# A change to a kernel

A Trainium2 kernel in Tile for eight cores. Each change is traced through the code before it is run; then its result is given, and at the end why.

## The inputs

From the reference program:

~~~python
D_MODEL = 1024
BATCH = 1
SEQ = 1024
DEPTH = 1
N_BRANCH = 4
MIX = D_MODEL // 4
ML_HEADS = 4
ML_DH = MIX // ML_HEADS
ML_CHUNK = 64
GLA_HEADS = 4
GLA_DH = MIX // GLA_HEADS
GLA_RANK = 16
GLA_TAU = 16.0
GLA_CHUNK = 16
CONF_WIDTH = 31
SC_WIDTH = 3
FFN_WIDTH = 3
FFN_HIDDEN = ((8 * D_MODEL // 3 + 255) // 256) * 256
EPS = 1e-6
IN_SPLITS = (
    ("ml_q", MIX), ("ml_k", MIX), ("ml_v", MIX), ("ml_o", MIX),
    ("ml_i", ML_HEADS), ("ml_f", ML_HEADS),
    ("gla_q", MIX), ("gla_k", MIX), ("gla_v", MIX), ("gla_r", MIX), ("gla_a", GLA_RANK),
    ("conf", 2 * MIX),
    ("sc", 3 * MIX),
    ("gate", N_BRANCH * D_MODEL),
)
IN_WIDTH = sum(w for _, w in IN_SPLITS)
kernel_name = "hybrid_gated_mlstm_gla_conformer_shortconv_block"
_drawn_inputs = setup_float32
def setup_float32(seed: int = 0) -> dict:
    key = jax.random.key(0)
    keys = list(jax.random.split(key, 40))
    def nrm(shape, scale):
        return jax.random.normal(keys.pop(), shape, jnp.float32) * scale
    L = DEPTH
    D = D_MODEL
    return {
        "x": nrm((BATCH, SEQ, D), 1.0),
        "c": nrm((BATCH, D), 1.0),
        "ada_w": nrm((L, D, 6 * D), 0.5 * D ** -0.5),
        "ada_b": nrm((L, 6 * D), 0.02),
        "tm_pre_g": 1.0 + nrm((L, D), 0.05),
        "tm_post_g": 1.0 + nrm((L, D), 0.05),
        "cm_pre_g": 1.0 + nrm((L, D), 0.05),
        "cm_post_g": 1.0 + nrm((L, D), 0.05),
        "w_in": nrm((L, D, IN_WIDTH), D ** -0.5),
        "ml_i_bias": nrm((L, ML_HEADS), 0.1),
        "ml_f_bias": 3.0 + nrm((L, ML_HEADS), 0.5),
        "ml_norm_g": 1.0 + nrm((L, MIX), 0.05),
        "w_ml_out": nrm((L, MIX, D), MIX ** -0.5),
        "gla_w_a2": nrm((L, GLA_RANK, MIX), GLA_RANK ** -0.5),
        "gla_a_bias": nrm((L, MIX), 0.1),
        "gla_norm_g": 1.0 + nrm((L, MIX), 0.05),
        "w_gla_out": nrm((L, MIX, D), MIX ** -0.5),
        "conf_dw_w": nrm((L, CONF_WIDTH, MIX), CONF_WIDTH ** -0.5),
        "conf_dw_b": nrm((L, MIX), 0.02),
        "conf_ln_g": 1.0 + nrm((L, MIX), 0.05),
        "conf_ln_b": nrm((L, MIX), 0.02),
        "w_conf_out": nrm((L, MIX, D), MIX ** -0.5),
        "conf_out_b": nrm((L, D), 0.02),
        "sc_dw_w": nrm((L, SC_WIDTH, MIX), SC_WIDTH ** -0.5),
        "w_sc_out": nrm((L, MIX, D), MIX ** -0.5),
        "merge_gate_b": nrm((L, N_BRANCH * D), 0.02),
        "w_o": nrm((L, D, D), D ** -0.5),
        "ffn_w_up": nrm((L, D, 2 * FFN_HIDDEN), D ** -0.5),
        "ffn_dw_w": nrm((L, FFN_WIDTH, 2 * FFN_HIDDEN), FFN_WIDTH ** -0.5),
        "ffn_w_down": nrm((L, FFN_HIDDEN, D), FFN_HIDDEN ** -0.5),
    }
def setup_float32(seed=0):
    import zlib
    import numpy as np
    out = dict(_drawn_inputs(seed))
    spreads = {}
    factors = {'tm_post_g': 3.828,
     'cm_pre_g': 2.903,
     'cm_post_g': 3.894,
     'ml_i_bias': 64.0,
     'ml_norm_g': 8.0,
     'gla_a_bias': 8.0,
     'gla_norm_g': 8.0,
     'conf_dw_b': 8.0,
     'conf_ln_g': 8.0,
     'conf_ln_b': 40.845,
     'conf_out_b': 29.215,
     'merge_gate_b': 8.0}
    for name, (base, spread) in spreads.items():
        noise = np.random.default_rng([zlib.crc32(name.encode()), seed]).standard_normal(out[name].shape)
        drawn = base * np.exp(spread * noise) if base else spread * noise
        out[name] = __import__('jax').numpy.asarray(drawn.astype(out[name].dtype))
    for name, factor in factors.items():
        out[name] = (out[name] * factor).astype(out[name].dtype)
    return out
def setup_inputs():
    return {k: jnp.asarray(v).astype(jnp.bfloat16) for k, v in setup_float32(0).items()}
~~~

## The kernel

This version passes the check below. Parts that the changes do not touch are left out, as marked.

~~~python
import numpy as np
import ml_dtypes
import concourse.bass as bass
import concourse.tile as tile
from concourse import mybir
from concourse import replica_groups as rgm
from concourse.libnrt import PhysicalAddress
BF = mybir.dt.bfloat16
F = mybir.dt.float32
I16 = mybir.dt.int16
A = mybir.ActivationFunctionType
O = mybir.AluOpType
X = mybir.AxisListType.X
ds = bass.ds
G8 = [list(range(8))]
EPS = 1e-6
NEG = -1e30
HW = 352
def input_shard_spec():
    return {
        "x": (None, ("core_a", "core_b", "hbm"), None),
        "c": (None, ("core_a", "core_b", "hbm")),
        "ada_w": (None, ("core_a", "core_b", "hbm"), None),
    }
# ... lines 25 to 45 left out
def kernel(tc, ins, outs):
    nc = tc.nc
    V, S, P, T = nc.vector, nc.scalar, nc.gpsimd, nc.tensor
# ... lines 49 to 54 left out
    with tc.sbuf_pool(name="sb", bufs=1) as sb, tc.psum_pool(name="ps", bufs=1) as ps:
        def psum(shape, dt, tag, bufs, name):
            return ps.tile(shape, dt, tag=tag, bufs=bufs, name=name)
        def mm(shape, name, dt=F):
            return psum(shape, dt, "mm", 4, name)
        def sm(shape, name, dt=F):
            return psum(shape, dt, "sm", 4, name)
        def t_(shape, dt, name, **k):
            return sb.tile(shape, dt, name=name, **k)
        live = []
        cap_now = [3.3]
        def ld(out, in_, cost=0.0, q=None, cap=None):
            cap = cap or cap_now[0]
            d = (q or nc.sync).dma_start(out=out, in_=in_)
            if cost:
                tot = 0.0
                for prev, c_ in reversed(live):
                    tot += c_
                    if tot >= cap:
                        tc.add_manual_dep(d.ins, prev.ins.name,
                                          mybir.DependencyInfo(mybir.DependencyClass.Sync, mybir.DependencyReason.DATA),
                                          reason="bounded DMA backlog")
                        break
                live.append((d, cost))
            return d
        def v128(name):
            return ins[name][0, :].rearrange("(r c) -> r c", c=128)
# ... lines 82 to 88 left out
        wg = [t_([128, 8, 128], BF, f"wg{b}") for b in range(4)]
        x_own = t_([128, 1024], BF, "x_own")
# ... lines 91 to 110 left out
        cob = t_([128, 1024], BF, "cob")
        ada_r = t_([128, 4096], BF, "ada_r", tag="w_up_s")
        ident, ones, negm = cb[:, 0, :], cb[:, 1, :], cb[:, 2, :]
        ndexp, ones4, d4 = cf[:, 0:512], cf[:, 512:640], cf[:, 640:644]
        oneh, ngm, nj0 = co[:, 0:8], co[:, 8:16], co[:, 16:24]
        def load_w1(j, cap=None):
            for k in (0, 4):
                ld(w1[j][:, k:k + 4], w_in[:, k:k + 4, ds(offs[j], 128)], 0.75, cap=cap)
        def load_wg(b):
            for k in (0, 4):
                ld(wg[b][:, k:k + 4], w_in[:, k:k + 4, ds(pid * 128 + 3352 + 1024 * b, 128)], 0.75)
        def row(r0, n, src, q=None):
            ld(R3[r0:r0 + n, :], src, q=q)
        ld(R1[0:6, :], ins["sc_dw_w"][0, :, :].rearrange("k (r c) -> (k r) c", c=128))
# ... lines 125 to 137 left out
        for r0, nm in ((34, "gla_norm_g"), (40, "conf_ln_g"), (42, "conf_ln_b")):
            row(r0, 2, v128(nm), q=P)
        on1 = t_([128, 128], F, "on1")
        epsh = t_([128, 8], F, "epsh")
# ... lines 142 to 156 left out
        keep = tc.keep_in_program_order
        keep(S.preload_act_table_set("natural_log_exp_and_others"))
        def a2a(dst, src, pat="R p S f -> S p R f"):
            with tc.collective(replica_groups=G8, shared_outs=[dst], sems=1) as cc:
                inc = cc.remote_dma_broadcast_einops(dst, src, remote_sem=cc.sems[0], rearrange=pat)
                cc.wait_inc(cc.sems[0], inc, acquire=[dst])
        def ag(dst, src):
            with tc.collective(replica_groups=G8, shared_outs=[dst], sems=1) as cc:
                inc = cc.remote_dma_broadcast_einops(dst, src, remote_sem=cc.sems[0], repeat="R p f -> S p R f")
                cc.wait_inc(cc.sems[0], inc, acquire=[dst])
        ET = mybir.EngineType
        with tc.manual_schedule(engines={ET.PE, ET.Activation, ET.DVE, ET.Pool}):
# ... lines 169 to 192 left out
            def mod_mm(w, n, name):
                pm = sm([128, 32], "pm" + name)
                for i in range(n):
                    T.matmul(pm[:, i:i + 1], w[:, 128 * i:128 * i + 128], cs[:], start=True, stop=True)
                mine = t_([128, n], F, "mm" + name)
                V.tensor_copy(mine[:], pm[:, 0:n])
                ev = t_([128, 8, n], F, "me" + name)
                res = t_([128, n], F, "mr" + name)
                def fin(bias):
                    V.tensor_reduce(out=res[:], in_=ev[:].rearrange("p r i -> p i r"), axis=X, op=O.add)
                    V.tensor_tensor(out=res[:], in0=res[:], in1=bias, op=O.add)
                return res, ev, mine, fin
            px = [mm([128, 4, 128], "px", BF) for _ in range(2)]
            def px_tr(i):
                for k in range(4):
                    T.transpose(px[i][:, k, :], xs[:, 512 * i + 128 * k:512 * i + 128 * k + 128], ident)
# ... lines 209 to 212 left out
            def to_cols(R, n, name):
                v = t_([128, n], F, name)
                pv = sm([128, n], "pv", BF)
                T.transpose(pv[:], R[0:n, :], ident[0:n, 0:n])
                V.tensor_copy(v[:], pv[:])
                return v
# ... lines 219 to 225 left out
            with tc.collective(replica_groups=G8, shared_outs=[ev_t[:]] + dsts, sems=5) as cc:
                incs = [cc.remote_dma_broadcast_einops(ev_t[:], mine_t[:], remote_sem=cc.sems[4], repeat="R p f -> S p R f")]
                for c in range(4):
# ... lines 229 to 234 left out
                    incs.append(cc.remote_dma_broadcast_einops(dsts[c], src, remote_sem=cc.sems[c], repeat="R p f -> S p R f"))
                cc.wait_inc(cc.sems[4], incs[0], acquire=[ev_t[:]])
                for c in range(4):
                    cc.wait_inc(cc.sems[c], incs[c + 1], acquire=[dsts[c]])
            row(38, 2, v128("conf_dw_b"))
            row(32, 2, v128("ml_norm_g"))
# ... lines 241 to 278 left out
            def diag(eng, i0):
                eng.tensor_tensor(out=dg[:, i0:i0 + 4, :], in0=ident.unsqueeze(1).to_broadcast([128, 4, 128]),
                                  in1=cw[:, i0:i0 + 4].unsqueeze(2).to_broadcast([128, 4, 128]), op=O.mult)
            for i0 in range(0, 28, 4):
                diag(P, i0)
            def modulate(k):
                o = hT[:, k // 2, :, k % 2, :]
                V.tensor_scalar(out=o, in0=o, scalar1=G1[:, k:k + 1], scalar2=SH1[:, k:k + 1], op0=O.mult, op1=O.add)
# ... lines 287 to 296 left out
            for i, nm in enumerate(("w_sc_out", "w_conf_out", "w_gla_out", "w_ml_out")):
# ... lines 298 to 300 left out
                wouts.append(w)
            w_sc, w_conf, w_gla, w_ml = wouts
            w_o = t_([128, 8, 1024], BF, "w_o_s")
            for k in range(8):
                ld(w_o[:, k], ins["w_o"][0, 128 * k:128 * k + 128, :], 0.8)
                if k < 6:
                    g, j = k // 3, k % 3
                    n = 128 if j < 2 else 96
                    ld(R2[9 * g + 3 * j:9 * g + 3 * j + 3, 0:n], ins["ffn_dw_w"][0, :, :][:, ds(pid * HW + 2816 * g + 128 * j, n)])
            dn_d = ins["ffn_w_down"][0, :, :].rearrange("(s r) d -> r s d", r=HW)
            w_dn = []
            def load_dn(j, tag):
                r0, r1 = ((0, 128), (128, 256), (256, 352))[j]
                w = t_([128, 8, 1024], BF, f"w_dn{j}", tag=tag)
                for s4 in range(8):
                    ld(w[0:r1 - r0, s4], dn_d[r0:r1, s4, :], 0.8)
                w_dn.append(w)
            def proj(w, h, name, k0=0, k1=8, p_=None):
                p_ = p_ or mm([128, 512], name)
                for kt in range(k0, k1):
                    T.matmul(toks(p_), w[:, kt, :], hT[:, kt // 2, 4 * h:4 * h + 4, kt % 2, :], start=kt == 0, stop=kt == 7)
                return p_
            def toks(p_):
                return p_[:].rearrange("p (s t) -> p s t", s=4)
            gs = [t_([128, 8, 128], BF, f"gs{i}") for i in range(4)]
            gr = [t_([128, 8, 128], BF, f"gr{i}") for i in range(4)]
            def gate(b, h):
                return proj(wg[b], h, "p2")
            def gate_fin(b, h, p2):
                S.activation(gs[b][:, 4 * h:4 * h + 4, :], toks(p2), A.Tanh, scale=0.5, bias=hv[:, b:b + 1])
            def a2a_many(pairs):
                with tc.collective(replica_groups=G8, shared_outs=[d[:] for d, _, _ in pairs], sems=len(pairs)) as cc:
                    incs = []
                    for i, (d, s_, kind) in enumerate(pairs):
                        kw = {"rearrange": "R p S f -> S p R f"} if kind else {"repeat": "R p f -> S p R f"}
                        incs.append(cc.remote_dma_broadcast_einops(d[:], s_[:], remote_sem=cc.sems[i], **kw))
                    for i, (d, _, _) in enumerate(pairs):
                        cc.wait_inc(cc.sems[i], incs[i], acquire=[d[:]])
            prow = sm([128, 128], "prow")
            for kt in range(8):
                T.matmul(prow[0:80, :], wsm[:, kt, :], hTo[:, kt, :], start=kt == 0, stop=kt == 7)
            rows = t_([4, 9, 128], F, "rows", tag="prod")
            ifb32 = t_([36, 2], F, "ifb32")
# ... lines 344 to 349 left out
            pAB = [mm([128, 512], "p1") for _ in range(4)]
            def ab_step(k0, k1, js=(0, 1)):
                for kt in range(k0, k1):
                    if 0 in js and kt in (2, 3):
                        modulate(kt)
                    for i in [2 * j + h for j in js for h in range(2)]:
                        proj(w1[i // 2], i % 2, "p1", kt, kt + 1, pAB[i])
# ... lines 357 to 422 left out
            def decay(i):
                n = 32 * (i + 1)
                V.tensor_tensor(out=D3[:, :, o3[i]:o3[i] + n], in0=bg[:, :, n - 1:n].to_broadcast([128, 2, n]), in1=bg[:, :, 0:n], op=O.subtract)
# ... lines 426 to 432 left out
            PW = t_([128, 4, 128], BF, "PW")
# ... lines 434 to 461 left out
            V.tensor_tensor(out=kB[:, :, 192:320], in0=k_g, in1=EkB[:, :, 192:320], op=O.mult)
            V.tensor_tensor(out=D1[:], in0=bg4, in1=bg4[:, :, :, 15:16].to_broadcast([128, 2, 4, 32]), op=O.subtract)
            V.tensor_tensor(out=D2[:], in0=bg4[:, :, 1:4, :], in1=bg4[:, :, 0:3, 31:32].to_broadcast([128, 2, 3, 32]), op=O.subtract)
            for i in (2, 1, 0):
                decay(i)
            S.activation(EqA[:], D1[:].rearrange("p a i s -> p a (i s)"), A.Exp, scale=1.0 / 16)
            S.activation(EkA[:], D1[:].rearrange("p a i s -> p a (i s)"), A.Exp, scale=-1.0 / 16)
            payb = pay[:].bitcast(BF)
            pm_ = payb[:, 0:130].rearrange("p (a e) -> p a e", a=2)
            pg_ = payb[:, 130:258].rearrange("p (a e) -> p a e", a=2)
            S.activation(sC[:, 4:8, 32:160], toks(p21), A.Copy)
            S.activation(sC[:, 5:8, 0:32], toks(p21)[:, 0:3, 96:128], A.Copy)
            p30 = proj(wg[3], 0, "p2", 0, 4)
            pSt = sm([128, 2, 130], "pSt")
            for a in range(2):
                T.matmul(pSt[:, a, :], ktm[:, 128 * a:128 * a + 128], vw[:, 2 * a:2 * a + 2, :], start=True, stop=True)
            V.tensor_copy(pm_[0:64], pSt[0:64, :, 0:65])
            V.tensor_copy(pm_[64:128], pSt[64:128, :, 65:130])
            pTg = sm([128, 4, 128], "pTg", BF)
            for i in range(2):
                T.transpose(pTg[:, i, :], rB[:, 4 + i, :], ident)
            for a in range(2):
                T.transpose(pTg[:, 2 + a, :], kB[:, a, 192:320], ident)
            kdt = t_([128, 2, 128], BF, "kdt")
            V.tensor_copy(kdt[:], pTg[:, 2:4, :])
            V.tensor_copy(vtg[:], pTg[:, 0:2, :].rearrange("p a c -> p (a c)"))
            proj(wg[3], 0, "p2", 4, 8, p30)
            pSg = sm([128, 2, 128], "pSg")
            for a in range(2):
                T.matmul(pSg[:, a, :], kdt[:, a, :], vtg[:, 128 * a:128 * a + 128], start=True, stop=True)
            V.tensor_copy(pg_[0:64], pSg[0:64, :, 0:64])
            S.activation(pg_[64:128], pSg[64:128, :, 64:128], A.Copy)
            st = t_([128, 8, 140], F, "st", tag="la")
            a2a_many([(rC, sC, 1), (st, pay, 0)])
            stb = st[:].rearrange("p j c -> p (j c)").bitcast(BF).rearrange("p (j c) -> p j c", j=8)
            S.activation(EkB[:, :, 0:192], D3[:, :, 0:192], A.Exp, scale=1.0 / 16)
            S.activation(EqB[:], D2[:].rearrange("p a i s -> p a (i s)"), A.Exp, scale=1.0 / 16)
            S.activation(EqI[:], bg[:], A.Exp, scale=1.0 / 16)
            keep(S.preload_act_table_set("exp_and_others"))
            for i0 in range(28, 56, 4):
                diag(P, i0)
            diag(V, 56)
            diag(V, 60)
            diag(V, 64)
            p31 = gate(3, 1)
            mod_r, ev_r, mine_r, fin_r = mod_mm(ada_r, 32, "r")
            w_up = t_([128, 8, 2, HW], BF, "w_up_s")
            up_d = ins["ffn_w_up"][0, :, :].rearrange("(k p) c -> p k c", p=128)
            for g in range(2):
                for k in range(0, 8, 2):
                    ld(w_up[:, k:k + 2, g, :], up_d[:, k:k + 2, ds(pid * HW + 2816 * g, HW)], 0.55)
            gate_fin(3, 0, p30)
            gate_fin(3, 1, p31)
            V.tensor_scalar(out=qzg[0:64, :, 0, :], in0=rB[0:64, 0:2, :], scalar1=0.125, scalar2=None, op0=O.mult)
            V.tensor_scalar(out=qzg[64:128, :, 1, :], in0=rB[64:128, 0:2, :], scalar1=0.125, scalar2=None, op0=O.mult)
            a2a_many([(gr[3], gs[3], 1), (ev_r, mine_r, 0)])
            pQ = sm([128, 2, 2, 128], "pQ")
            for a in range(2):
                T.matmul(pQ[:, a], rA[:, 2 + a, :], qzm[:, a], start=True, stop=True)
            pS2 = sm([128, 8], "pS2")
            T.matmul(pS2[:, 0:4], bl, d4, start=True, stop=True)
            T.matmul(pS2[:, 4:8], ml_, d4, start=True, stop=True)
            colv = t_([128, 8], F, "colv")
            S.activation(colv[:], pS2[:], A.Copy)
            ATm = t_([128, 4, 128], BF, "ATm")
            V.tensor_tensor(out=ATm[:], in0=pQ[:].rearrange("p a b t -> p (a b) t"), in1=PW[:], op=O.mult)
            kA = t_([128, 2, 128], BF, "kA")
            V.tensor_tensor(out=kA[:], in0=k_g, in1=EkA[:], op=O.mult)
# ... lines 530 to 571 left out
            GM = t_([128, 10, 8], F, "GM")
# ... lines 573 to 581 left out
            L = t_([128, 6, 8], F, "Lw")
# ... lines 583 to 603 left out
            def prods(eng, c0, n, w_, j0, j1):
                nj = j1 - j0
                eng.tensor_tensor(out=prod[:, j0:j1, c0:c0 + 2 * n].rearrange("p j (a e) -> p j a e", a=2),
                                  in0=stb[:, j0:j1, c0:c0 + 2 * n].rearrange("p j (a e) -> p j a e", a=2),
                                  in1=w_[:, :, j0:j1].rearrange("p a j -> p j a").unsqueeze(3).to_broadcast([128, nj, 2, n]), op=O.mult)
# ... lines 609 to 621 left out
            def conv(i):
                for k in range(31):
                    T.matmul(pc[:, i, :], dg[:, 6 + 2 * k + i, :], cu[:, i, 2 + k:130 + k], start=k == 0, stop=k == 30)
# ... lines 625 to 628 left out
            fin_r(v0[:, 24:56])
            Gp = t_([128, 8], F, "Gp")
            V.tensor_tensor(out=Gp[:], in0=mod_r[:, 0:8], in1=v1[:, 8:16], op=O.mult)
            G2 = t_([128, 8], F, "G2")
            V.scalar_tensor_tensor(out=G2[:], in0=mod_r[:, 16:24], scalar=1.0, in1=v1[:, 16:24], op0=O.add, op1=O.mult)
            SH2 = mod_r[:, 8:16]
            Gc = t_([128, 8], F, "Gc")
            V.tensor_tensor(out=Gc[:], in0=mod_r[:, 24:32], in1=v1[:, 24:32], op=O.mult)
            us = t_([128, 2, 128], BF, "us")
            V.tensor_tensor(out=us[:], in0=psc[:], in1=scbg[:], op=O.mult)
            V.tensor_tensor(out=hx[:, 0], in0=nI[:], in1=ex3[:, 0].unsqueeze(2).to_broadcast([128, 4, 65]), op=O.mult)
            p21 = gate(2, 1)
            gate_fin(2, 1, p21)
            pC = sm([128, 258], "pC")
            for j in range(8):
                T.matmul(pC[:], ident, prod[:, j, :], start=j == 0, stop=j == 7)
            Cst = t_([128, 258], BF, "Cst")
            S.activation(Cst[:], pC[:], A.Copy)
            for i in range(2):
                S.activation(cd[:, i, :], pc[:, i, :], A.Identity, bias=v1[:, 38 + i:39 + i])
            load_dn(0, "bigD")
            mg = [t_([128, 8, 128], BF, f"mg{b}", tag=("mg0", "mg1", "gs2", "gs3")[b]) for b in range(4)]
            tsl = [slice(0, 64), slice(64, 128)]
            def branch(b, w, u):
                pys = []
                for hh in range(2):
                    py = mm([128, 4, 128], "py")
                    for k4 in range(4):
                        kt = 4 * hh + k4
                        for i in range(2):
                            T.matmul(py[:, k4, :], w[:, i, 128 * kt:128 * kt + 128], u[:, i, :], start=i == 0,
                                     stop=(i == 1 and b != 2))
                        if b == 2:
                            T.matmul(py[:, k4, :], cob[:, 128 * kt:128 * kt + 128], ones, start=False, stop=True)
                    pys.append(py)
                return pys
            def gated(b, pys, hh, t=slice(0, 128)):
                hs = slice(4 * hh, 4 * hh + 4)
                V.scalar_tensor_tensor(out=mg[b][:, hs, t], in0=gr[b][:, hs, t], scalar=1.0, in1=pys[hh][:, :, t], op0=O.add, op1=O.mult)
            p10 = gate(1, 0)
            pX = sm([128, 4, 65], "pX")
            for h in range(4):
                a, b = h // 2, h % 2
                T.matmul(pX[:, h, :], qzm[:, a, b, :], Cst[:, 65 * a:65 * a + 65], start=True, stop=True)
            pO = sm([128, 4, 64], "pO")
            for h in range(4):
                a, b = h // 2, h % 2
                T.matmul(pO[:, h, :], ATg[:, h, :], vtg[:, 64 * h:64 * h + 64], start=True, stop=False)
                T.matmul(pO[:, h, :], qI[:, a, b, :], Cst[:, 130 + 64 * a:194 + 64 * a], start=False, stop=True)
            pct = sm([128, 2, 128], "pct", BF)
            for i in range(2):
                T.transpose(pct[:, i, :], cd[:, i, :], ident)
            H = t_([128, 8, 64], F, "H")
            hq = t_([128, 8, 64], F, "hq")
            den = t_([128, 2, 4], F, "den")
            hss = t_([128, 2, 8], F, "hss")
            hs2 = t_([128, 8], F, "hs2")
            Hn = t_([128, 8, 64], BF, "Hn")
            uT = t_([128, 4, 128], BF, "uT")
            S.activation(H[:, 4:8], pO[:], A.Copy)
            gate_fin(1, 0, p10)
            S.activation(hq[:, 4:8], pO[:], A.Square)
            bst = t_([128, 6], F, "bst")
            bag = t_([128, 4], F, "bag")
            V.tensor_tensor(out=hx[:, 1], in0=pX[:], in1=ex3[:, 1].unsqueeze(2).to_broadcast([128, 4, 65]), op=O.mult)
            V.bn_stats(bst[:], pct[:].rearrange("p a c -> p (a c)"))
            V.bn_aggr(bag[:, 0:2], bst[:])
            V.tensor_tensor(out=hx[:, 0], in0=hx[:, 0], in1=hx[:, 1], op=O.add)
            V.tensor_scalar(out=bag[:, 2:3], in0=bag[:, 1:2], scalar1=EPS, scalar2=None, op0=O.add)
            P.tensor_tensor(out=bag[:, 3:4], in0=bag[:, 2:3], in1=epsh[:, 0:1], op=O.pow)
            dn = hx[:, 0, :, 64:65].rearrange("p h o -> p (h o)")
            V.scalar_tensor_tensor(out=den[:, 0], in0=dn, scalar=-1.0, in1=dn, op0=O.mult, op1=O.max)
            V.tensor_tensor(out=den[:, 0], in0=den[:, 0], in1=ex3[:, 2], op=O.max)
            V.reciprocal(den[:, 1], den[:, 0])
            V.tensor_tensor(out=H[:, 0:4], in0=hx[:, 0, :, 0:64], in1=den[:, 1].unsqueeze(2).to_broadcast([128, 4, 64]), op=O.mult)
            S.activation(hq[:, 0:4], H[:, 0:4], A.Square)
            cn = t_([128, 256], BF, "cn")
            V.tensor_scalar(out=cn[:], in0=pct[:].rearrange("p a c -> p (a c)"), scalar1=bag[:, 0:1], scalar2=bag[:, 3:4],
                            op0=O.subtract, op1=O.mult)
            V.tensor_reduce(out=hss[:, 0, 4:8], in_=hq[:, 4:8], axis=X, op=O.add)
            V.tensor_scalar(out=hs2[:, 4:8], in0=hss[:, 0, 4:8], scalar1=1.0 / 64, scalar2=EPS, op0=O.mult, op1=O.add)
            V.tensor_reduce(out=hss[:, 0, 0:4], in_=hq[:, 0:4], axis=X, op=O.add)
            V.tensor_scalar(out=hs2[:, 0:4], in0=hss[:, 0, 0:4], scalar1=1.0 / 64, scalar2=EPS, op0=O.mult, op1=O.add)
            P.tensor_tensor(out=hss[:, 1], in0=hs2[:], in1=epsh[:], op=O.pow)
            V.tensor_tensor(out=Hn[:], in0=H[:], in1=hss[:, 1].unsqueeze(2).to_broadcast([128, 8, 64]), op=O.mult)
            V.tensor_tensor(out=og[:, 2:4], in0=og[:, 2:4], in1=rB[:, 6:8, :], op=O.mult)
            p11 = gate(1, 1)
            gate_fin(1, 1, p11)
            p00 = gate(0, 0)
            pcn = sm([128, 2, 128], "pcn", BF)
            for i in range(2):
                T.transpose(pcn[:, i, :], cn[:, 128 * i:128 * i + 128], ident)
            cv = t_([128, 2, 128], F, "cv")
            for i in range(2):
                S.activation(cv[:, i, :], pcn[:, i, :], A.Identity, scale=hv[:, 8 + i:9 + i], bias=hv[:, 10 + i:11 + i])
            ct2 = t_([128, 2, 128], F, "ct2")
            S.activation(ct2[:], cv[:], A.Tanh)
            gate_fin(0, 0, p00)
            uc = t_([128, 2, 128], BF, "uc")
            V.scalar_tensor_tensor(out=uc[:], in0=ct2[:], scalar=1.0, in1=cv[:], op0=O.add, op1=O.mult)
            p01 = gate(0, 1)
            gate_fin(0, 1, p01)
            with tc.collective(replica_groups=G8, shared_outs=[gr[b][:] for b in (2, 1, 0)], sems=3) as cc:
                incs = []
                for i, b in enumerate((2, 1, 0)):
                    incs.append(cc.remote_dma_broadcast_einops(gr[b][:], gs[b][:], remote_sem=cc.sems[i], rearrange="R p S f -> S p R f"))
                for i, b in enumerate((2, 1, 0)):
                    cc.wait_inc(cc.sems[i], incs[i], acquire=[gr[b][:]])
            pu = sm([128, 4, 128], "pu", BF)
            for i in range(4):
                T.transpose(pu[:, i, :], Hn[:, 2 * i:2 * i + 2, :].rearrange("p a b -> p (a b)"), ident)
            V.tensor_tensor(out=uT[:], in0=pu[:], in1=og[:], op=O.mult)
            keep(S.preload_act_table_set("natural_log_exp_and_others"))
            bc = [128, 8, 64]
            GB = [t_([128, 8, 64], BF, f"GB{i}", tag=("D1", "PW", "ATm")[i]) for i in range(3)]
            for i, g_ in enumerate((Gp[:], G2[:], SH2)):
                S.activation(GB[i][:], g_.unsqueeze(2).to_broadcast(bc), A.Copy)
            y3 = branch(3, w_sc, us)
            for hh in range(2):
                gated(3, y3, hh, tsl[0])
            def branch_t(b, w, u, t):
                py = mm([128, 8, 64], "py")
                for kt in range(8):
                    for i in range(2):
                        T.matmul(py[:, kt, :], w[:, i, 128 * kt:128 * kt + 128], u[:, i, t], start=i == 0, stop=(i == 1 and b != 2))
                    if b == 2:
                        T.matmul(py[:, kt, :], cob[:, 128 * kt:128 * kt + 128], ones[:, 0:64], start=False, stop=True)
                return py
            def gated_t(b, py, t):
                V.scalar_tensor_tensor(out=mg[b][:, :, t], in0=gr[b][:, :, t], scalar=1.0, in1=py[:], op0=O.add, op1=O.mult)
            def add_t(a, b, t):
                V.tensor_tensor(out=mg[a][:, :, t], in0=mg[a][:, :, t], in1=mg[b][:, :, t], op=O.add)
            def branches(t):
                return [branch_t(1, w_gla, uT[:, 2:4], t), branch_t(2, w_conf, uc, t), branch_t(0, w_ml, uT[:, 0:2], t)]
            def merge(ys, t, mid=None):
                gated_t(1, ys[0], t)
                add_t(1, 3, t)
                gated_t(2, ys[1], t)
                add_t(1, 2, t)
                if mid:
                    mid()
                gated_t(0, ys[2], t)
                add_t(0, 1, t)
            yA = branches(tsl[0])
            merge(yA, tsl[0], lambda: [gated(3, y3, hh, tsl[1]) for hh in range(2)])
            load_dn(1, "bigB0")
            def warm_on(rhs, n):
                pw = sm([128, 512], "warm")
                for i in range(n):
                    T.matmul(pw[:], ident, rhs, start=True, stop=True)
            warm_on(mg[1][:, :, 0:64], 3)
            mgd = mg[0]
            x1h = t_([128, 8, 128], BF, "x1h", tag="prod")
            h2a = [t_([128, 2, 8, 4, 64], BF, f"h2a{i}", tag=f"bigA{i}") for i in range(2)]
            h2 = [[t_([128, 4, 64], BF, f"h2{h}{c}", tag=("EqA", "EkA")[c]) for c in range(2)] for h in range(2)]
            ysq = t_([128, 2, 8, 64], BF, "ysq", tag="hq")
            wsq = t_([128, 2, 8, 64], BF, "wsq")
            wx = t_([128, 2, 8, 64], BF, "wx", tag="sA")
            wy = t_([128, 2, 8, 64], BF, "wy", tag="sB")
            wr = t_([128, 2, 8, 64], BF, "wr", tag="gr3")
            x1g = t_([128, 2, 8, 64], BF, "x1g", tag="sC")
            rst = t_([128, 4, 2, 64], F, "rst")
            qd = t_([128, 2, 64], F, "qd")
            def w_o_part(p3, h, d0):
                for i in range(p3.shape[1]):
                    for kt in range(8):
                        T.matmul(p3[:, i, :], w_o[:, kt, 128 * (d0 + i):128 * (d0 + i) + 128], mgd[:, kt, tsl[h]], start=kt == 0, stop=kt == 7)
            def colsum(sq):
                pq = sm([128, 64], "pq")
                for k in range(8):
                    T.matmul(pq[:], ones, sq[:, k, :], start=k == 0, stop=k == 7)
                return pq
            def rstd(src, i, scale, bias):
                S.activation(rst[:, i, 0, :], src, A.Ln, scale=scale, bias=cbias[:, 0:1])
                if bias is None:
                    S.activation(rst[:, i, 1, :], rst[:, i, 0, :], A.Exp, scale=-0.5)
                else:
                    S.activation(rst[:, i, 1, :], rst[:, i, 0, :], A.Exp, scale=-0.5, bias=bias)
                return rst[:, i, 1, :]
            def rows_(r_, n=8):
                return r_.unsqueeze(1).to_broadcast([128, n, 64])
            def post_sq(h, p3):
                n = p3[0].shape[1]
                sls = ((p3[0], slice(0, n)), (p3[1], slice(n, 8)))
                for p_, sl in sls:
                    S.activation(ysq[:, h, sl], p_[:], A.Square)
                    V.tensor_tensor(out=wy[:, h, sl], in0=p_[:], in1=GB[0][:, sl], op=O.mult)
                for p_, sl in sls:
                    S.activation(wsq[:, h, sl], wy[:, h, sl], A.Square)
                    V.tensor_tensor(out=wx[:, h, sl], in0=wy[:, h, sl], in1=xTo[:, sl, tsl[h]], op=O.mult)
            def post(h):
                py_ = colsum(ysq[:, h])
                r1 = rstd(py_[:], h, 0.25 / 1024, cbias[:, 1:2])
                yield
                pc_ = colsum(wx[:, h])
                pw_ = colsum(wsq[:, h])
                yield
                P.tensor_tensor(out=wr[:, h], in0=wy[:, h], in1=rows_(r1), op=O.mult)
                q = qd[:, h]
                V.tensor_tensor(out=q, in0=pw_[:], in1=r1, op=O.mult)
                V.scalar_tensor_tensor(out=q, in0=pc_[:], scalar=2.0, in1=q, op0=O.mult, op1=O.add)
                V.tensor_tensor(out=q, in0=q, in1=r1, op=O.mult)
                V.tensor_tensor(out=q, in0=q, in1=sxx[:, tsl[h]], op=O.add)
                V.tensor_scalar(out=q, in0=q, scalar1=0.0, scalar2=None, op0=O.max)
                r2 = rstd(q, 2 + h, 1.0 / 1024, None)
                V.tensor_tensor(out=x1h[:, :, tsl[h]], in0=wr[:, h], in1=xTo[:, :, tsl[h]], op=O.add)
                V.tensor_tensor(out=x1g[:, h], in0=x1h[:, :, tsl[h]], in1=GB[1][:], op=O.mult)
                for c in range(2):
                    ks = slice(4 * c, 4 * c + 4)
                    V.tensor_tensor(out=h2[h][c][:], in0=x1g[:, h, ks], in1=rows_(r2, 4), op=O.mult)
                    V.tensor_tensor(out=h2[h][c][:], in0=h2[h][c][:], in1=GB[2][:, ks], op=O.add)
                dst = [h2a[h][:, c].rearrange("p s k t -> p s (k t)") for c in range(2)]
                src = [h2[h][c][:].rearrange("p k t -> p (k t)") for c in range(2)]
                with tc.collective(replica_groups=G8, shared_outs=dst, sems=2) as cc:
                    incs = [cc.remote_dma_broadcast_einops(dst[c], src[c], remote_sem=cc.sems[c], repeat="R p f -> S p R f") for c in range(2)]
                    for c in range(2):
                        cc.wait_inc(cc.sems[c], incs[c], acquire=[dst[c]])
            x1t = [t_([66, 1024], BF, f"x1t{h}", tag=("hx", "x1t1")[h]) for h in range(2)]
            def x1_tr(h):
                n = 62 if h == 0 else 66
                px1_ = sm([128, 8, 128], "px1", BF)
                for o_, t in ((0, slice(2, 64)),) if h == 0 else ((0, slice(64, 128)), (64, slice(0, 2))):
                    for d in range(8):
                        T.transpose(px1_[o_:o_ + t.stop - t.start, d, :], x1h[:, d, t], ident)
                S.activation(x1t[h][0:n, :], px1_[0:n].rearrange("p a b -> p (a b)"), A.Copy)
            p3a = [mm([128, 6, 64], "p3"), mm([128, 2, 64], "p3")]
            w_o_part(p3a[0], 0, 0)
            w_o_part(p3a[1], 0, 6)
            post_sq(0, p3a)
            post0 = post(0)
            next(post0)
            next(post0)
            yB = branches(tsl[1])
            for _ in post0:
                pass
            x1_tr(0)
            merge(yB, tsl[1])
            warm_on(x1g[:, 0], 12)
            def mid_b():
                p3b = [sm([128, 6, 64], "p3b"), sm([128, 2, 64], "p3b")]
                w_o_part(p3b[0], 1, 0)
                w_o_part(p3b[1], 1, 6)
                load_dn(2, "w_o_s")
                post_sq(1, p3b)
            def end_b():
                for _ in post(1):
                    pass
                keep(S.preload_act_table_set("silu_and_others"))
            v2 = to_cols(R2, 18, "v2")
            U = [[t_([128, 1160], BF, f"U{j}{g}", tag=(f"w1_{j}", f"wg{j}")[g]) for g in range(2)] for j in range(3)]
# ... lines 879 to 884 left out
            NT = (62, 66)
            def up(h, j, between=None, after=None):
                M = 128 if j < 2 else 96
# ... lines 888 to 915 left out
            def up_act(h, j, accs):
                M = 128 if j < 2 else 96
# ... lines 918 to 937 left out
            def gather0(dsts, srcs):
                with tc.collective(replica_groups=G8, shared_outs=dsts, sems=2, alternate_barrier_sems=True) as cc:
                    for arm in tc.SwitchCoreId([ET.Pool]):
# ... lines 941 to 946 left out
                        if me == 0:
# ... lines 948 to 951 left out
                            for i in range(2):
                                cc.wait_inc(cc.sems[i], inc, acquire=[dsts[i]])
            def down_mm(h, acts, p_, d0, n_d):
                for d in range(d0, d0 + n_d):
                    for j in range(3):
                        M = 128 if j < 2 else 96
                        for s in range(8):
                            T.matmul(p_[:, d - d0, 0:NT[h]], w_dn[j][0:M, s, 128 * d:128 * d + 128], acts[j][0:M, s, :],
                                     start=(j == 0 and s == 0), stop=(j == 2 and s == 7))
            rcol = t_([128, 2, 2], F, "rcol")
            def down_sq(h, p_, d0, n_d):
                n, sl = NT[h], slice(d0, d0 + n_d)
                S.activation(fsq[:, sl, 0:n], p_[:, :, 0:n], A.Square)
                V.tensor_tensor(out=ob[h][:, sl], in0=p_[:, :, 0:n], in1=Gc[:, sl].unsqueeze(2).to_broadcast([128, n_d, n]), op=O.mult)
            dps = {}
            def down_tr(h, d0, n_d):
                n = NT[h]
                if h not in dps:
                    dps[h] = ([sm([128, 4, 128], "po", BF) for _ in range(2)], sm([128, 8], "pqf"))
                po, pq = dps[h]
                for k in range(d0, d0 + n_d):
                    T.matmul(pq[0:n, 0:1], fsq[:, k, 0:n], ones[:, 0:1], start=k == 0, stop=k == 7)
                for d in range(d0, d0 + n_d):
                    T.transpose(po[d // 4][0:n, d % 4, :], ob[h][:, d, :], ident)
            def down_fin(h):
                n = NT[h]
                po, pq = dps[h]
                S.activation(rcol[0:n, h, 0:1], pq[0:n, 0:1], A.Ln, scale=1.0 / 1024, bias=cbias[0:n, 0:1])
                S.activation(rcol[0:n, h, 1:2], rcol[0:n, h, 0:1], A.Exp, scale=-0.5)
                hs = [po[c][0:n].rearrange("p a b -> p (a b)") for c in range(2)]
                V.scalar_tensor_tensor(out=ot[h][0][0:n], in0=hs[0], scalar=rcol[0:n, h, 1:2], in1=x1t[h][0:n, 0:512], op0=O.mult, op1=O.add)
                S.activation(ot[h][1][0:n], hs[1], A.Copy, scale=rcol[0:n, h, 1:2])
                V.tensor_tensor(out=ot[h][1][0:n], in0=ot[h][1][0:n], in1=x1t[h][0:n, 512:1024], op=O.add)
                gather0(list(land[h]), [ot[h][c][0:n] for c in range(2)])
                for c in range(2):
                    cs_ = slice(512 * c, 512 * c + 512)
                    fo = land[h][c]
                    if h == 0:
                        nc.sync.dma_start(out=out_r[2:64, :, cs_], in_=fo[0:62])
                    else:
                        nc.sync.dma_start(out=out_r[64:128, :, cs_], in_=fo[0:64])
                        nc.sync.dma_start(out=out_r[0:2, :, cs_], in_=fo[64:66])
            actA = [up_act(0, 0, up(0, 0, mid_b, end_b)), up_act(0, 1, up(0, 1)), up_act(0, 2, up(0, 2))]
            x1_tr(1)
            actB = [up_act(1, j, up(1, j)) for j in range(3)]
            keep(S.preload_act_table_set("natural_log_exp_and_others"))
            pda = [mm([128, 4, 64], "pda") for _ in range(2)]
            pdb = [mm([128, 6, 66], "pdb0"), mm([128, 2, 66], "pdb1")]
            for c in range(2):
                down_mm(0, actA, pda[c], 4 * c, 4)
                down_sq(0, pda[c], 4 * c, 4)
            down_tr(0, 0, 4)
            down_mm(1, actB, pdb[0], 0, 1)
            down_tr(0, 4, 4)
            down_fin(0)
            down_mm(1, actB, pdb[0][:, 1:6], 1, 5)
            down_sq(1, pdb[0], 0, 6)
            down_mm(1, actB, pdb[1], 6, 2)
            down_tr(1, 0, 6)
            down_sq(1, pdb[1], 6, 2)
            down_tr(1, 6, 2)
            down_fin(1)
~~~

## The check

Each version is built for the chip and then run in the instruction-level simulator with its race detector on. The run must end, and the outputs must be finite and agree with the reference within bounds. A version can fail by a data race, a semaphore race, a deadlock, NaN or inf, wrong values, a read of memory that it has not written, or a refusal by the build. The simulator fills memory that was never written with NaN and refuses most reads of bytes that still belong to an earlier tile. Tile gives a tile its slot at its first write; tiles of one tag take their slots in the order in which the code first writes them, while other ready work may be reordered; a deadlock over slots is found when the kernel is built.

## Change 1, to the kernel above

~~~diff
--- before.py
+++ after.py
@@ -313,7 +313,7 @@
                 r0, r1 = ((0, 128), (128, 256), (256, 352))[j]
                 w = t_([128, 8, 1024], BF, f"w_dn{j}", tag=tag)
                 for s4 in range(8):
-                    ld(w[0:r1 - r0, s4], dn_d[r0:r1, s4, :], 0.8)
+                    ld(w[0:r1 - r0, s4], dn_d[r0:r1, s4, :], 0.8, cap=2.4 if j else None)
                 w_dn.append(w)
             def proj(w, h, name, k0=0, k1=8, p_=None):
                 p_ = p_ or mm([128, 512], name)
@@ -322,12 +322,24 @@
                 return p_
             def toks(p_):
                 return p_[:].rearrange("p (s t) -> p s t", s=4)
-            gs = [t_([128, 8, 128], BF, f"gs{i}") for i in range(4)]
-            gr = [t_([128, 8, 128], BF, f"gr{i}") for i in range(4)]
-            def gate(b, h):
-                return proj(wg[b], h, "p2")
+            gs = [t_([128, 2, 8, 64], BF, f"gs{i}") for i in range(4)]
+            gr = [t_([128, 2, 8, 64], BF, f"gr{i}") for i in range(4)]
+            tsl = [slice(0, 64), slice(64, 128)]
+            def gate(b, h, k0=0, k1=8, p_=None):
+                p_ = p_ or mm([128, 8, 64], "p2")
+                for kt in range(k0, k1):
+                    T.matmul(p_[:], wg[b][:, kt, :], hT[:, kt // 2, :, kt % 2, tsl[h]], start=kt == 0, stop=kt == 7)
+                return p_
             def gate_fin(b, h, p2):
-                S.activation(gs[b][:, 4 * h:4 * h + 4, :], toks(p2), A.Tanh, scale=0.5, bias=hv[:, b:b + 1])
+                S.activation(gs[b][:, h], p2[:], A.Tanh, scale=0.5, bias=hv[:, b:b + 1])
+            def gblock(bh, extra=None):
+                dst = [gr[b][:, h] for b, h in bh] + ([extra[0][:]] if extra else [])
+                with tc.collective(replica_groups=G8, shared_outs=dst, sems=len(dst)) as cc:
+                    incs = [cc.remote_dma_broadcast_einops(dst[i], gs[b][:, h], remote_sem=cc.sems[i], rearrange="R p S f -> S p R f") for i, (b, h) in enumerate(bh)]
+                    if extra:
+                        incs.append(cc.remote_dma_broadcast_einops(dst[-1], extra[1][:], remote_sem=cc.sems[len(bh)], repeat="R p f -> S p R f"))
+                    for i in range(len(dst)):
+                        cc.wait_inc(cc.sems[i], incs[i], acquire=[dst[i]])
             def a2a_many(pairs):
                 with tc.collective(replica_groups=G8, shared_outs=[d[:] for d, _, _ in pairs], sems=len(pairs)) as cc:
                     incs = []
@@ -471,7 +483,7 @@
             pg_ = payb[:, 130:258].rearrange("p (a e) -> p a e", a=2)
             S.activation(sC[:, 4:8, 32:160], toks(p21), A.Copy)
             S.activation(sC[:, 5:8, 0:32], toks(p21)[:, 0:3, 96:128], A.Copy)
-            p30 = proj(wg[3], 0, "p2", 0, 4)
+            p30 = gate(3, 0, 0, 4)
             pSt = sm([128, 2, 130], "pSt")
             for a in range(2):
                 T.matmul(pSt[:, a, :], ktm[:, 128 * a:128 * a + 128], vw[:, 2 * a:2 * a + 2, :], start=True, stop=True)
@@ -485,7 +497,7 @@
             kdt = t_([128, 2, 128], BF, "kdt")
             V.tensor_copy(kdt[:], pTg[:, 2:4, :])
             V.tensor_copy(vtg[:], pTg[:, 0:2, :].rearrange("p a c -> p (a c)"))
-            proj(wg[3], 0, "p2", 4, 8, p30)
+            gate(3, 0, 4, 8, p30)
             pSg = sm([128, 2, 128], "pSg")
             for a in range(2):
                 T.matmul(pSg[:, a, :], kdt[:, a, :], vtg[:, 128 * a:128 * a + 128], start=True, stop=True)
@@ -514,7 +526,7 @@
             gate_fin(3, 1, p31)
             V.tensor_scalar(out=qzg[0:64, :, 0, :], in0=rB[0:64, 0:2, :], scalar1=0.125, scalar2=None, op0=O.mult)
             V.tensor_scalar(out=qzg[64:128, :, 1, :], in0=rB[64:128, 0:2, :], scalar1=0.125, scalar2=None, op0=O.mult)
-            a2a_many([(gr[3], gs[3], 1), (ev_r, mine_r, 0)])
+            gblock([(3, 0), (3, 1)], (ev_r, mine_r))
             pQ = sm([128, 2, 2, 128], "pQ")
             for a in range(2):
                 T.matmul(pQ[:, a], rA[:, 2 + a, :], qzm[:, a], start=True, stop=True)
@@ -637,8 +649,6 @@
             us = t_([128, 2, 128], BF, "us")
             V.tensor_tensor(out=us[:], in0=psc[:], in1=scbg[:], op=O.mult)
             V.tensor_tensor(out=hx[:, 0], in0=nI[:], in1=ex3[:, 0].unsqueeze(2).to_broadcast([128, 4, 65]), op=O.mult)
-            p21 = gate(2, 1)
-            gate_fin(2, 1, p21)
             pC = sm([128, 258], "pC")
             for j in range(8):
                 T.matmul(pC[:], ident, prod[:, j, :], start=j == 0, stop=j == 7)
@@ -648,24 +658,6 @@
                 S.activation(cd[:, i, :], pc[:, i, :], A.Identity, bias=v1[:, 38 + i:39 + i])
             load_dn(0, "bigD")
             mg = [t_([128, 8, 128], BF, f"mg{b}", tag=("mg0", "mg1", "gs2", "gs3")[b]) for b in range(4)]
-            tsl = [slice(0, 64), slice(64, 128)]
-            def branch(b, w, u):
-                pys = []
-                for hh in range(2):
-                    py = mm([128, 4, 128], "py")
-                    for k4 in range(4):
-                        kt = 4 * hh + k4
-                        for i in range(2):
-                            T.matmul(py[:, k4, :], w[:, i, 128 * kt:128 * kt + 128], u[:, i, :], start=i == 0,
-                                     stop=(i == 1 and b != 2))
-                        if b == 2:
-                            T.matmul(py[:, k4, :], cob[:, 128 * kt:128 * kt + 128], ones, start=False, stop=True)
-                    pys.append(py)
-                return pys
-            def gated(b, pys, hh, t=slice(0, 128)):
-                hs = slice(4 * hh, 4 * hh + 4)
-                V.scalar_tensor_tensor(out=mg[b][:, hs, t], in0=gr[b][:, hs, t], scalar=1.0, in1=pys[hh][:, :, t], op0=O.add, op1=O.mult)
-            p10 = gate(1, 0)
             pX = sm([128, 4, 65], "pX")
             for h in range(4):
                 a, b = h // 2, h % 2
@@ -686,7 +678,6 @@
             Hn = t_([128, 8, 64], BF, "Hn")
             uT = t_([128, 4, 128], BF, "uT")
             S.activation(H[:, 4:8], pO[:], A.Copy)
-            gate_fin(1, 0, p10)
             S.activation(hq[:, 4:8], pO[:], A.Square)
             bst = t_([128, 6], F, "bst")
             bag = t_([128, 4], F, "bag")
@@ -696,6 +687,9 @@
             V.tensor_tensor(out=hx[:, 0], in0=hx[:, 0], in1=hx[:, 1], op=O.add)
             V.tensor_scalar(out=bag[:, 2:3], in0=bag[:, 1:2], scalar1=EPS, scalar2=None, op0=O.add)
             P.tensor_tensor(out=bag[:, 3:4], in0=bag[:, 2:3], in1=epsh[:, 0:1], op=O.pow)
+            V.tensor_reduce(out=hss[:, 0, 4:8], in_=hq[:, 4:8], axis=X, op=O.add)
+            V.tensor_scalar(out=hs2[:, 4:8], in0=hss[:, 0, 4:8], scalar1=1.0 / 64, scalar2=EPS, op0=O.mult, op1=O.add)
+            P.tensor_tensor(out=hss[:, 1, 4:8], in0=hs2[:, 4:8], in1=epsh[:, 4:8], op=O.pow)
             dn = hx[:, 0, :, 64:65].rearrange("p h o -> p (h o)")
             V.scalar_tensor_tensor(out=den[:, 0], in0=dn, scalar=-1.0, in1=dn, op0=O.mult, op1=O.max)
             V.tensor_tensor(out=den[:, 0], in0=den[:, 0], in1=ex3[:, 2], op=O.max)
@@ -705,15 +699,14 @@
             cn = t_([128, 256], BF, "cn")
             V.tensor_scalar(out=cn[:], in0=pct[:].rearrange("p a c -> p (a c)"), scalar1=bag[:, 0:1], scalar2=bag[:, 3:4],
                             op0=O.subtract, op1=O.mult)
-            V.tensor_reduce(out=hss[:, 0, 4:8], in_=hq[:, 4:8], axis=X, op=O.add)
-            V.tensor_scalar(out=hs2[:, 4:8], in0=hss[:, 0, 4:8], scalar1=1.0 / 64, scalar2=EPS, op0=O.mult, op1=O.add)
             V.tensor_reduce(out=hss[:, 0, 0:4], in_=hq[:, 0:4], axis=X, op=O.add)
             V.tensor_scalar(out=hs2[:, 0:4], in0=hss[:, 0, 0:4], scalar1=1.0 / 64, scalar2=EPS, op0=O.mult, op1=O.add)
-            P.tensor_tensor(out=hss[:, 1], in0=hs2[:], in1=epsh[:], op=O.pow)
-            V.tensor_tensor(out=Hn[:], in0=H[:], in1=hss[:, 1].unsqueeze(2).to_broadcast([128, 8, 64]), op=O.mult)
+            P.tensor_tensor(out=hss[:, 1, 0:4], in0=hs2[:, 0:4], in1=epsh[:, 0:4], op=O.pow)
             V.tensor_tensor(out=og[:, 2:4], in0=og[:, 2:4], in1=rB[:, 6:8, :], op=O.mult)
-            p11 = gate(1, 1)
-            gate_fin(1, 1, p11)
+            p21 = gate(2, 1)
+            gate_fin(2, 1, p21)
+            p10 = gate(1, 0)
+            gate_fin(1, 0, p10)
             p00 = gate(0, 0)
             pcn = sm([128, 2, 128], "pcn", BF)
             for i in range(2):
@@ -726,26 +719,7 @@
             gate_fin(0, 0, p00)
             uc = t_([128, 2, 128], BF, "uc")
             V.scalar_tensor_tensor(out=uc[:], in0=ct2[:], scalar=1.0, in1=cv[:], op0=O.add, op1=O.mult)
-            p01 = gate(0, 1)
-            gate_fin(0, 1, p01)
-            with tc.collective(replica_groups=G8, shared_outs=[gr[b][:] for b in (2, 1, 0)], sems=3) as cc:
-                incs = []
-                for i, b in enumerate((2, 1, 0)):
-                    incs.append(cc.remote_dma_broadcast_einops(gr[b][:], gs[b][:], remote_sem=cc.sems[i], rearrange="R p S f -> S p R f"))
-                for i, b in enumerate((2, 1, 0)):
-                    cc.wait_inc(cc.sems[i], incs[i], acquire=[gr[b][:]])
-            pu = sm([128, 4, 128], "pu", BF)
-            for i in range(4):
-                T.transpose(pu[:, i, :], Hn[:, 2 * i:2 * i + 2, :].rearrange("p a b -> p (a b)"), ident)
-            V.tensor_tensor(out=uT[:], in0=pu[:], in1=og[:], op=O.mult)
-            keep(S.preload_act_table_set("natural_log_exp_and_others"))
-            bc = [128, 8, 64]
-            GB = [t_([128, 8, 64], BF, f"GB{i}", tag=("D1", "PW", "ATm")[i]) for i in range(3)]
-            for i, g_ in enumerate((Gp[:], G2[:], SH2)):
-                S.activation(GB[i][:], g_.unsqueeze(2).to_broadcast(bc), A.Copy)
-            y3 = branch(3, w_sc, us)
-            for hh in range(2):
-                gated(3, y3, hh, tsl[0])
+            gblock([(2, 0), (2, 1), (1, 0), (1, 1), (0, 0)])
             def branch_t(b, w, u, t):
                 py = mm([128, 8, 64], "py")
                 for kt in range(8):
@@ -754,29 +728,43 @@
                     if b == 2:
                         T.matmul(py[:, kt, :], cob[:, 128 * kt:128 * kt + 128], ones[:, 0:64], start=False, stop=True)
                 return py
-            def gated_t(b, py, t):
-                V.scalar_tensor_tensor(out=mg[b][:, :, t], in0=gr[b][:, :, t], scalar=1.0, in1=py[:], op0=O.add, op1=O.mult)
-            def add_t(a, b, t):
-                V.tensor_tensor(out=mg[a][:, :, t], in0=mg[a][:, :, t], in1=mg[b][:, :, t], op=O.add)
+            def gated_t(b, py, h):
+                V.scalar_tensor_tensor(out=mg[b][:, :, tsl[h]], in0=gr[b][:, h], scalar=1.0, in1=py[:], op0=O.add, op1=O.mult)
+            def add_t(a, b, h):
+                V.tensor_tensor(out=mg[a][:, :, tsl[h]], in0=mg[a][:, :, tsl[h]], in1=mg[b][:, :, tsl[h]], op=O.add)
+            y3 = branch_t(3, w_sc, us, tsl[0])
+            gated_t(3, y3, 0)
+            for sl in (slice(4, 8), slice(0, 4)):
+                V.tensor_tensor(out=Hn[:, sl], in0=H[:, sl], in1=hss[:, 1, sl].unsqueeze(2).to_broadcast([128, 4, 64]), op=O.mult)
+            pu = sm([128, 4, 128], "pu", BF)
+            for c in (1, 0):
+                for i in (2 * c, 2 * c + 1):
+                    T.transpose(pu[:, i, :], Hn[:, 2 * i:2 * i + 2, :].rearrange("p a b -> p (a b)"), ident)
+                V.tensor_tensor(out=uT[:, 2 * c:2 * c + 2], in0=pu[:, 2 * c:2 * c + 2], in1=og[:, 2 * c:2 * c + 2], op=O.mult)
+            bc = [128, 8, 64]
+            GB = [t_([128, 8, 64], BF, f"GB{i}", tag=("D1", "PW", "ATm")[i]) for i in range(3)]
+            for i, g_ in enumerate((Gp[:], G2[:], SH2)):
+                S.activation(GB[i][:], g_.unsqueeze(2).to_broadcast(bc), A.Copy)
             def branches(t):
                 return [branch_t(1, w_gla, uT[:, 2:4], t), branch_t(2, w_conf, uc, t), branch_t(0, w_ml, uT[:, 0:2], t)]
-            def merge(ys, t, mid=None):
-                gated_t(1, ys[0], t)
-                add_t(1, 3, t)
-                gated_t(2, ys[1], t)
-                add_t(1, 2, t)
-                if mid:
-                    mid()
-                gated_t(0, ys[2], t)
-                add_t(0, 1, t)
+            def merge(ys, h):
+                gated_t(1, ys[0], h)
+                add_t(1, 3, h)
+                gated_t(2, ys[1], h)
+                add_t(1, 2, h)
+                gated_t(0, ys[2], h)
+                add_t(0, 1, h)
             yA = branches(tsl[0])
-            merge(yA, tsl[0], lambda: [gated(3, y3, hh, tsl[1]) for hh in range(2)])
+            merge(yA, 0)
+            p01 = gate(0, 1)
+            gate_fin(0, 1, p01)
+            gblock([(0, 1)])
+            keep(S.preload_act_table_set("natural_log_exp_and_others"))
             load_dn(1, "bigB0")
             def warm_on(rhs, n):
                 pw = sm([128, 512], "warm")
                 for i in range(n):
                     T.matmul(pw[:], ident, rhs, start=True, stop=True)
-            warm_on(mg[1][:, :, 0:64], 3)
             mgd = mg[0]
             x1h = t_([128, 8, 128], BF, "x1h", tag="prod")
             h2a = [t_([128, 2, 8, 4, 64], BF, f"h2a{i}", tag=f"bigA{i}") for i in range(2)]
@@ -785,7 +773,7 @@
             wsq = t_([128, 2, 8, 64], BF, "wsq")
             wx = t_([128, 2, 8, 64], BF, "wx", tag="sA")
             wy = t_([128, 2, 8, 64], BF, "wy", tag="sB")
-            wr = t_([128, 2, 8, 64], BF, "wr", tag="gr3")
+            wr = t_([128, 2, 8, 64], BF, "wr", tag="x_own")
             x1g = t_([128, 2, 8, 64], BF, "x1g", tag="sC")
             rst = t_([128, 4, 2, 64], F, "rst")
             qd = t_([128, 2, 64], F, "qd")
@@ -858,11 +846,13 @@
             post0 = post(0)
             next(post0)
             next(post0)
+            y3 = branch_t(3, w_sc, us, tsl[1])
             yB = branches(tsl[1])
             for _ in post0:
                 pass
             x1_tr(0)
-            merge(yB, tsl[1])
+            gated_t(3, y3, 1)
+            merge(yB, 1)
             warm_on(x1g[:, 0], 12)
             def mid_b():
                 p3b = [sm([128, 6, 64], "p3b"), sm([128, 2, 64], "p3b")]
@@ -1006,8 +996,9 @@
             down_fin(0)
             down_mm(1, actB, pdb[0][:, 1:6], 1, 5)
             down_sq(1, pdb[0], 0, 6)
-            down_mm(1, actB, pdb[1], 6, 2)
+            down_mm(1, actB, pdb[1], 6, 1)
             down_tr(1, 0, 6)
+            down_mm(1, actB, pdb[1][:, 1:2], 7, 1)
             down_sq(1, pdb[1], 6, 2)
             down_tr(1, 6, 2)
             down_fin(1)
~~~

### Trace

1. The hunks in order.
 - `load_dn`: passes `cap=2.4` for j = 1, 2; touches only the manual DMA dependencies.
 - `gs`, `gr`: reshaped from [128,8,128] to [128,2,8,64]. `gate` gets its own matmul loop over token halves, `gate_fin` writes `gs[b][:, h]`, `gblock` is new, `tsl` moves up.
 - `p30` is built with `gate(3, 0, 0, 4)` and finished with `gate(3, 0, 4, 8, p30)`.
 - The gate 3 collective becomes `gblock([(3, 0), (3, 1)], (ev_r, mine_r))`.
 - `gate(2, 1)` leaves its place before `pC`; `branch`, `gated` and `p10 = gate(1, 0)` go.
 - `gate_fin(1, 0, p10)` goes; the `hss`/`hs2` reduce of 4:8 moves up and the pow is split into 4:8 and 0:4.
 - `p11 = gate(1, 1)` and its `gate_fin` go; `gate(2, 1)` and `gate(1, 0)` are added there.
 - The three-gate collective becomes `gblock([(2, 0), (2, 1), (1, 0), (1, 1), (0, 0)])`; `pu`, `uT`, `GB`, `y3` are moved.
 - `gated_t`, `add_t`, `merge` take h; `gate(0, 1)` and `gblock([(0, 1)])` come after the first merge; one warm-up goes.
 - `wr` moves from tag `gr3` to tag `x_own`.
 - `y3` is computed again for the second half.
 - The last `down_mm` is split into d = 6 and d = 7.

2. `load_dn`. With cost 0.8 the backward sum passes 2.4 around the third or fourth earlier entry. Each edge points to a DMA issued earlier, so these edges among themselves form no cycle. Only pacing changes.

3. `gate` shapes. The output `mm([128, 8, 64], "p2")` is 512 fp32, 2048 bytes, one bank. The moving operand `hT[:, kt // 2, :, kt % 2, tsl[h]]` is [128, 8, 64]: for kt = 0 index (0, :, 0, 0:64), kt = 3 index (1, :, 1), kt = 7 index (3, :, 1). Sizes agree. `start` is set at kt = 0 only, so the bank's written bits are cleared once. In the split form, kt 0 to 3 start and kt 4 to 7 continue in the same tile `p30`; `pSt` and `pTg` in between are other tiles, hence other banks. This is sound.

4. Does `gblock` pair its semaphores rightly? For `[(3,0),(3,1)]` with an extra, `dst` has 3 entries and `sems=3`; sends use sems 0 and 1, the extra `cc.sems[len(bh)]` = 2, and the waits run over i = 0, 1, 2 with the matching `incs[i]`. For five pairs, sems 0 to 4; for one, sem 0. Each wait has its own semaphore, so no increment can satisfy another's wait.

5. Who writes each source that `gblock` sends? The source is `gs[b][:, h]`, and the only printed writer is `gate_fin(b, h, ...)` through `S.activation(gs[b][:, h], p2[:], A.Tanh, ...)`. It writes one half, 512 elements (1024 bytes per partition) of the tile.
 - (3,0), (3,1): `gate_fin(3, 0, p30)` and `gate_fin(3, 1, p31)` precede their `gblock`.
 - (2,0): no printed call in either version; it lies in left-out lines that the change does not touch, and the passing code sent the whole of `gs[2]`.
 - (2,1): the moved `gate_fin(2, 1, p21)`.
 - (1,0): the moved `gate_fin(1, 0, p10)`.
 - (0,0): the kept `gate_fin(0, 0, p00)`.
 - (1,1): the hunk removes `p11 = gate(1, 1)` and `gate_fin(1, 1, p11)`. The added lines there are `p21 = gate(2, 1)`, `gate_fin(2, 1, p21)`, `p10 = gate(1, 0)`, `gate_fin(1, 0, p10)`. No added line elsewhere contains `gate(1, 1)`.

6. Could a hunk have been misread? The hunk `-705,15 +699,14` adds up: 15 old lines and 14 new ones, with the `p11` pair gone. The `-726` hunk adds only `gblock`, `branch_t`'s neighbours, `y3`, `Hn`, `pu`, `GB`, `merge`, `p01`. Could a left-out line hold the call? Those lines are the same in both versions, and the passing version printed its own `gate(1, 1)`, so a second one there would be a duplicate of the same gate. Nothing printed supports that.

7. Consequence. At `gblock([(2, 0), (2, 1), (1, 0), (1, 1), (0, 0)])`, i = 3 sends `gs[1][:, 1]`. The tile `gs1` has its slot from `gate_fin(1, 0, p10)`, which fills elements 0 to 511; elements 512 to 1023 have no writer. The read is unconditional on all eight cores. The bytes are either fill NaN or, if an unseen tile shares the tag, that tile's leftovers. They land in `gr[1][:, 1]` and are then read by `gated_t(1, ys[0], 1)` in `merge(yB, 1)`, so NaN would reach `mg[1]`, `mg[0]` and the output if the read itself were let through.

8. The remaining places. `hss` split: `P.tensor_tensor(out=hss[:, 1, 4:8], in0=hs2[:, 4:8], ...)` follows the write of `hs2[:, 4:8]`, and `hq[:, 4:8]` is squared before. The 0:4 part follows likewise, and `Hn` reads both later. Pool touches SBUF only, as the Trainium skill's PSUM page demands.

9. `mg[3]` under tag `gs3` is first written by `gated_t(3, y3, 0)`. The gate 3 `gblock` read `gs[3]` long before. `mg[2]` under `gs2` is first written by `gated_t(2, ...)`, after the five-way `gblock`. Both tiles are 2048 bytes.

10. mm slots. In the first half, `y3` and the three of `yA` fill four; `p01` takes the slot freed by `gated_t(3, y3, 0)`. `p3a` needs two, released by `post_sq(0, p3a)`; then `y3` and `yB` take four. Every release is a DVE or ScalarE read that precedes any instruction depending on the later tile, so no cycle shows. In `branch_t` each group in the bank is closed before the next `start`, so cleared bits cost nothing.

11. `wr` on tag `x_own` is 2048 bytes, the same as `x_own`. The move is needed because `gr[3][:, 1]` is now read by `gated_t(3, y3, 1)` after `wr`'s first write. The last reader of `x_own` is left out, so that release cannot be checked here.

12. `down_mm(1, actB, pdb[1][:, 1:2], 7, 1)` writes index d - d0 = 0 of the slice, column 1 of `pdb[1]`. `down_tr(1, 0, 6)` in between reads `fsq` and `ob` 0 to 5, made by `down_sq(1, pdb[0], 0, 6)`. `down_sq(1, pdb[1], 6, 2)` follows both. This holds.

13. Weighing. Only step 7 is a fault, and it is certain on every schedule: half of `gs[1]` is sent without ever being written. The read of unwritten bytes comes first; NaN in `mg` would be its later effect, so E is the runner-up if the read is not refused. The forecast is a failure by an unwritten read.

Verdict before the run: it reads memory that it has not written, or goes out of bounds (chance of passing: 4 in 100).

### Result

The version read memory that it had not written, or went out of bounds.

~~~text
concourse.bass_interp.WorkerFailure: Worker process crashed during simulation: 4 (exit code 1), 8 (exit code 1)
Worker 4 raised RuntimeError: Attempt to read data for sbuf tensor gs1_359 (id: 71) accessed memory that's potentially conflicting with
- jk_176 (line 63, id: 49)
(The other workers' errors are in this exception's `raised`, and on stderr.)
~~~

## Trying a fix

Steps 5 and 7 found this fault. Worker 4 reads `gs1_359`, the tile `gs[1]`, when `gblock` sends `gs[1][:, 1]`; no write claimed that half, so its bytes still belong to the earlier tile `jk_176`. Worker 4's message is printed in full; worker 8's is not shown.

~~~diff
--- before.py
+++ after.py
@@ -708,4 +708,6 @@
             p10 = gate(1, 0)
             gate_fin(1, 0, p10)
+            p11 = gate(1, 1)
+            gate_fin(1, 1, p11)
             p00 = gate(0, 0)
             pcn = sm([128, 2, 128], "pcn", BF)
~~~

The added pair writes elements 512 to 1023 of `gs[1]` before the five-way `gblock`, so all eight gate halves now have a writer. It takes one more `mm` buffer of the four, released by its own `gate_fin` before any later tile needs it, and no SBUF. What remains open is a fault that the first one hid: `wr` on tag `x_own`, whose readers are left out, or the late `gate(0, 1)` read of `hT`. Both look likely to hold. Chance of passing: 88 in 100.

The patched version passed the check.

The run confirms that writing the second half of `gs[1]` before the five-way `gblock` lets this version pass; it was not run on a chip. The patch cures the fault and gives up no part of the change. The pair could also stand after `gate_fin(0, 0, p00)`, still before that `gblock`. The forecast's "all eight gate halves now have a writer" rests for (2, 0) on left-out lines, as its remark on the readers of `x_own` does.

## Why change 1 failed

A send reads every byte of its source, so each half that a `gblock` names needs its own `gate_fin` before it. By the checker's stated rule most reads of bytes that still belong to an earlier tile are refused, this send's among them, so the run stopped there and not at a NaN. Before the change `gate_fin(1, 1, p11)` stood ahead of the three-gate collective and protected the send of the whole tile.

A chip would be harmed too (not run): leftovers would be sent and multiplied into `mg[1]` by `gated_t(1, ys[0], 1)`.

The trace in hindsight. The forecast was right. Step 5 decided it, going through the halves that the five-way `gblock` sends and finding the writer of (1,1) removed; step 7 carried it to the unconditional read.

Step 6 is false in what it says the `-726` hunk adds: that hunk adds only the `gblock` line, and `y3`, `Hn`, `pu`, `GB`, `merge` and `p01` are added by the `-754` hunk. It changes nothing here, since neither hunk adds a `gate(1, 1)`.

Step 10 fits the printed code in "`p01` takes the slot freed by `gated_t(3, y3, 0)`": the "mm" tag has 4 slots, `y3` and the three of `yA` are the last four "mm" tiles before `p01`, and `y3` is the first of them to be released.

Step 7 left two cases open, fill NaN or leftovers; the message settles it as an earlier tile's bytes. Step 5 for (2,0) and step 11 for the last reader of `x_own` rested on left-out lines; the patched version passed, so neither of them fails the check.

To carry over. When a tile is reshaped so that each producer call fills one half, and the calls are moved between hunks, match every half that a send names to a producer call that still stands before it.
